# A change to a kernel

A Trainium2 kernel in raw Bass. Each change is traced through the code before it is run; then its result is given, and at the end why.

## The inputs

From the reference program:

~~~python
D_MODEL = 1024
BATCH = 1
SEQ = 128
DEPTH = 2
DEC_BATCH = 1
DEC_SEQ = 256
PAST_LEN = 128
GRID_W = 64
CHUNK = 128
Q_BLOCK = 128
SGU_GROUPS = 4
SGU_WIDTH = 256
MLA_HEADS = 4
MLA_Q_LORA = 256
MLA_KV_LORA = 128
MLA_NOPE = 64
MLA_ROPE = 32
MLA_V = 64
NA_HEADS = 4
NA_HEAD_DIM = 64
NA_WIN_ROWS = 8
NA_WIN_COLS = 16
DIFF_HEADS = 4
DIFF_QK_DIM = 64
DIFF_V_DIM = 2 * DIFF_QK_DIM
N_BRANCHES = 4
PEER_HEADS = 8
PEER_N_KEYS = 128
PEER_N_EXPERTS = PEER_N_KEYS * PEER_N_KEYS
PEER_KEY_DIM = 256
PEER_TOPK = 16
PEER_TOKEN_BLOCK = 128
ROPE_THETA = 10000.0
LN_EPS = 1e-6
NEG_BIG = -1e30
DEEPNORM_ALPHA = (2 * DEPTH) ** 0.25
DEEPNORM_BETA = (8 * DEPTH) ** -0.25
SPLITS = (SGU_WIDTH, SGU_WIDTH,
          MLA_Q_LORA, MLA_KV_LORA, MLA_ROPE,
          NA_HEADS * NA_HEAD_DIM, NA_HEADS * NA_HEAD_DIM, NA_HEADS * NA_HEAD_DIM,
          DIFF_HEADS * 2 * DIFF_QK_DIM, DIFF_HEADS * 2 * DIFF_QK_DIM, DIFF_HEADS * DIFF_V_DIM)
IN_WIDTH = sum(SPLITS)
~~~

The reference program's inputs, by name, type and shape:

~~~text
x_prompt: float32 [1, 128, 1024]
x_sample: float32 [1, 256, 1024]
cache_mla_ckv: float32 [1, 2, 128, 128]
cache_mla_krope: float32 [1, 2, 128, 32]
cache_na_k: float32 [1, 2, 128, 4, 64]
cache_na_v: float32 [1, 2, 128, 4, 64]
cache_diff_k: float32 [1, 2, 128, 4, 128]
cache_diff_v: float32 [1, 2, 128, 4, 128]
c: float32 [1, 1024]
c_ctx: float32 [1024]
w_mod: float32 [2, 1024, 6144]
b_mod: float32 [2, 6144]
w_in: float32 [2, 1024, 3232]
sgu_norm_g: float32 [2, 256]
sgu_w: float32 [2, 4, 128, 128]
sgu_b: float32 [2, 4, 128]
mla_q_norm_g: float32 [2, 256]
mla_w_uq: float32 [2, 256, 384]
mla_kv_norm_g: float32 [2, 128]
mla_w_ukv: float32 [2, 128, 512]
na_rpb: float32 [2, 4, 15, 31]
diff_lambda_q1: float32 [2, 64]
diff_lambda_k1: float32 [2, 64]
diff_lambda_q2: float32 [2, 64]
diff_lambda_k2: float32 [2, 64]
diff_norm_g: float32 [2, 128]
w_branch_a: float32 [2, 256, 1024]
w_branch_b: float32 [2, 256, 1024]
w_branch_c: float32 [2, 256, 1024]
w_branch_d: float32 [2, 512, 1024]
w_gate: float32 [2, 1024, 4096]
b_gate: float32 [2, 4096]
w_out: float32 [2, 1024, 1024]
ln1_g: float32 [2, 1024]
ln1_b: float32 [2, 1024]
peer_w_q: float32 [2, 1024, 2048]
peer_subkeys: float32 [2, 8, 2, 128, 128]
peer_u: float32 [2, 16384, 1024]
peer_v: float32 [2, 16384, 1024]
ln2_g: float32 [2, 1024]
ln2_b: float32 [2, 1024]
~~~

## The kernel

This version passes the check below. Parts that the changes do not touch are left out, as marked.

~~~python
from contextlib import ExitStack
import math
import numpy as np
import concourse.bass as bass
from concourse import mybir
F32 = mybir.dt.float32
I32 = mybir.dt.int32
U32 = mybir.dt.uint32
ALU = mybir.AluOpType
ACT = mybir.ActivationFunctionType
AX = mybir.AxisListType
P = 128
D = 1024
KD = D // P
DEPTH = 2
NT = 3
GRID_W = 64
EPS = 1e-6
ALPHA = (2 * DEPTH) ** 0.25
HEADS = 4
NOPE, ROPE, MV = 64, 32, 64
MQK = NOPE + ROPE
NA_D = 64
DQK, DV = 64, 128
PH, TOPK, NKEYS = 8, 16, 128
NEXP = NKEYS * NKEYS
KSEL = PH * TOPK
NEG_BIG = -1e30
LOWEST = -3.0e38
IN_W = 3232
AU, AV, CQ, CKV, KR, NQ, NK, NV, DQ, DK, DVO = 0, 256, 512, 768, 896, 928, 1184, 1440, 1696, 2208, 2720
C_CKV, C_KR, C_NK, C_NV, C_DK, C_DV, C_W = 0, 128, 160, 416, 672, 1184, 1696
OUT_A, OUT_B, OUT_C, OUT_D = 0, 256, 512, 768
R_SG, R_KVG, R_DG, R_LAM, R_L1G, R_W = 0, 256, 384, 512, 768, 2816
C_BM, C_BG, C_SB, C_QG, C_LI, C_LO, C_L2, COLS = 0, 48, 80, 84, 86, 88, 89, 105
K_ID, K_MA, K_IO, K_C16, K_S16, K_C32, K_S32, K_EPS, K_SU, K_W = 0, 128, 384, 400, 432, 464, 528, 592, 593, 595
W_SLOT = 1024
W_RING = 6
TT_FIRST = [0, 3, 7, 11]
B_NQ, B_NK, B_DQ, B_DK, TT_BLOCKS = 3, 5, 7, 11, 15
TT_SRC = [[CQ, CQ + 128, CKV], [NQ, NQ + 128, NK, NK + 128],
          [DQ + 128 * i for i in range(4)], [DK + 128 * i for i in range(4)]]
TT_CACHE = {0: [(2, C_CKV)], 1: [(2, C_NK), (3, C_NK + 128)], 3: [(i, C_DK + 128 * i) for i in range(4)]}
BRANCH_K = [2, 2, 2, 4]
HEAD_LAG = 2
GELU_LAG = 5
P_BUFS = 6
SMALL_UQ, SMALL_KV = 0, 1
S_UKV, S_SW = 0, 512
STAGES = [(0, (0,)), (0, (1, 2)), (1, (0,)), (1, (1, 2))]
LATENT, CONTEXT = (1, 3), (0, 2)
EXPERT_TILES = [(0, 0), (0, 1), (0, 2), (1, 0), (1, 1), (1, 2)]
TILE_NO = {lt: n for n, lt in enumerate(EXPERT_TILES)}
TILES = len(EXPERT_TILES)
TIGHT, TOGETHER = (0, 3), (4, 5)
SMALL = 8
PAIR = 2
PAIR_STEPS = KSEL // PAIR
SUM_LAG = 2
QUARTER = P // 4
V_STEPS = QUARTER
FILL = 4
FILLS = V_STEPS // FILL
Z_TOKENS = 2 * FILL * 4
Z_WORDS = QUARTER * (Z_TOKENS + 1) - 1
RINGS = 11
MORE = 10
CELLS = RINGS + MORE
PACKED = RINGS // 2 + MORE // 2
MORE_AT = 13184
def token_of(o):
    return QUARTER * (o % 4) + o // 4
M_BANKS = 6
HEAD_GROUPS = 4
HG = PH // HEAD_GROUPS
TOPK_PIECES = 15
GROUP = HG * TOPK
BEST_PIECE = 11
def spread(ap, axis, n):
    shape = list(ap.shape)
    shape[axis] = n
    return ap.broadcast_to(shape)
def heads_of(m):
    return [(i, kind, h) for kind in "BCD" for i in range(len(STAGES[m][1])) for h in range(HEADS)]
def head_step(m, w):
    heads = heads_of(m)
    scores = [("s", m, w, n) for n in range(2 if heads[w][1] == "D" else 1)] if w < len(heads) else []
    pt = [("pt", m, w - HEAD_LAG)] if 0 <= w - HEAD_LAG < len(heads) else []
    o = [("o", m, w - HEAD_LAG - 1)] if w > HEAD_LAG else []
    return scores, pt + o
def branch_items(m, b):
    ot = [("ot", m, b, k) for k in range(BRANCH_K[b])]
    out = []
    for half in range(2):
        gates = [("gate", m, b, 4 * half + n) for n in range(4)]
        products = [("br", m, b, 4 * half + n) for n in range(4)]
        if half == 0:
            out += {0: ot, 3: gates + ot}.get(b, ot + gates) + products
        else:
            out += gates + products
    if b == 3:
        out[len(out) // 2:len(out) // 2] = [("ln1_rows", m)] + [("gb", m, q) for q in range(2)]
    return out
def gates_first(m):
    return [("gate", m, 0, n) for n in range(4)]
def middle_order(m):
    heads = heads_of(m)
    per = len(heads) // 3
    for w in range(len(heads) + HEAD_LAG + 1):
        p = min(w // per, 2)
        i = w - p * per
        scores, rest = head_step(m, w)
        if i == 0:
            wait = HEAD_LAG + 1 if p else 0
            steps = per if p < 2 else per + HEAD_LAG + 1
            late = [x for x in branch_items(m, p) if x not in gates_first(m)]
            share = [[] for _ in range(steps)]
            for n, x in enumerate(late):
                share[wait + n * (steps - wait) // len(late)].append(x)
        yield from scores
        yield from share[i]
        yield from rest
def mod_stage(l):
    return CONTEXT[l]
def modt(l, j):
    return ("modt", mod_stage(l), j, l)
def mod_items(l, parts):
    out, parts = [], list(parts)
    for n, j in enumerate(parts):
        out += [("mod", mod_stage(l), j, l)] + ([modt(l, parts[n - 1])] if n else [])
    return out + [modt(l, parts[-1])]
def stage_items(m):
    l, tiles = STAGES[m]
    T = len(tiles)
    blocks = T + (m in LATENT)
    out = [("begin", m)]
    early = [("hT", m, 0, q) for q in range(2)] if m == LATENT[1] else []
    if m == CONTEXT[0]:
        out += mod_items(l, range(4))
    if not early:
        out += [("hT", m, i, q) for i in range(T) for q in range(2)]
    for j in range(7):
        for i in range(T):
            if early and (j, i) == (0, 1):
                out += [("hT", m, i, q) for q in range(2)]
            out.append(("proj", m, j, i))
        if m == CONTEXT[0]:
            out += ([modt(l, 3 + j)] if j else [])
            if j < 6:
                out += [("mod", m, 4 + j, l)]
    out += [("norms", m)] + gates_first(m)
    out += [("sgu", m, i) for i in range(T)]
    out += [("tt", m, i, g) for i in range(blocks) for g in range(4) if i < T or g in TT_CACHE]
    out += [("mq", m, i) for i in range(T)]
    out += [("kv", m, b) for b in range(blocks)]
    out += [("mqt", m, i) for i in range(T)]
    out += [("mkt", m, b) for b in range(blocks)]
    out += list(middle_order(m)) + [("outs", m)] + branch_items(m, 3)
    out += [("mix", m, j, i) for j in range(2) for i in range(T)]
    for i in range(T):
        out += [("ln1", m, i)] + [("h2T", m, i, q) for q in range(2)]
    out += [("h2", m, i, q) for i in range(T) for q in range(2)]
    under_queries = [("topk", m, 0, g, n) for g in range(T) for n in range(TOPK_PIECES)]
    under = 12
    for q in range(4):
        for c in range(4 * q, 4 * q + 4):
            out.append(("pq", m, c))
            if q:
                share = -(-len(under_queries) // under)
                out += under_queries[:share]
                del under_queries[:share]
                under -= 1
        out += [("ps", m, i, q) for i in range(T)]
    for i in range(T):
        for g in range(HEAD_GROUPS):
            for n in range(TOPK_PIECES):
                if i or g >= T:
                    out.append(("topk", m, i, g, n))
                if i and (g, n) == (0, 4) and m != LATENT[1]:
                    out.append(("xi", m, i - 1))
                if m == CONTEXT[1] and (g, n) == (2, 0):
                    out += [("first", LATENT[1])] + [("hT", LATENT[1], 0, q) for q in range(2)]
    return out + ([("xi", m, T - 1)] if m != LATENT[1] else [])
def begun(kind, m):
    if m == LATENT[1]:
        return [0] if kind == "first" else [1]
    return list(range(len(STAGES[m][1])))
def work():
    stages = [stage_items(m) for m in range(len(STAGES))]
    latent = STAGES[1][1]
    def proj(j):
        return [("proj", 1, j, i) for i in range(len(latent))]
    begin = [("begin", 1)] + [("hT", 1, i, q) for i in range(len(latent)) for q in range(2)]
    early = begin + [x for j in range(7) for x in proj(j)] + gates_first(1)
    behind = {("proj", 0, 1, 0): begin, ("outs", 0): proj(0), ("ln1", 0, 0): proj(1), ("ps", 0, 0, 3): proj(2)}
    first = stages[0].index(("ps", 0, 0, 3)) + 1
    out, late = [], stages[0][first:]
    for x in stages[0][:first]:
        out += [x] + behind.get(x, [])
    rest = proj(3) + proj(4) + proj(5) + proj(6) + mod_items(0, [10]) + mod_items(0, [11]) + gates_first(1)
    step = -(-len(late) // len(rest))
    for n, x in enumerate(rest):
        out += [x] + late[step * n:step * (n + 1)]
    ahead = mod_items(1, range(12))
    chosen = stages[1].index(("topk", 1, 1, 0, 0))
    third = [x for x in stages[1][chosen:] if x != ("xi", 1, 0)]
    for x in stages[1][:chosen]:
        if x not in early:
            out.append(x)
            share = 5 if x == ("norms", 1) else 1 if x[0] == "o" else 0
            out += ahead[:share]
            del ahead[:share]
    assert not ahead
    out += [("xi", 1, 0)]
    spread_over = [x for x in stages[2] if x[0] == "proj"]
    share = -(-len(third) // (len(spread_over) - 1))
    for x in stages[2]:
        out.append(x)
        if x in spread_over:
            out += third[:share]
            del third[:share]
    assert not third
    out += stages[3]
    assert len(out) == len(set(out)) == sum(len(x) for x in stages) + 4 + 24
    return out
WORK = work()
PLACE = {x: n for n, x in enumerate(WORK)}
def cost(x):
    T = len(STAGES[x[1]][1])
    return {"mod": 5, "modt": 1, "hT": 1, "proj": 7, "norms": 12 * T, "gate": 1.8 * T, "sgu": 1, "tt": 1,
            "mq": 2, "kv": 1, "mqt": 1, "mkt": 1, "s": 1.5, "pt": 1, "o": 1, "ot": 1, "br": 0.6 * T, "outs": 8, "gb": 1.5,
            "mix": 7, "ln1": 9, "h2T": 2, "h2": 1, "pq": 1.8 * T, "ps": 1, "topk": 1}.get(x[0], 0)
CHAIN = ("norms", "sgu", "tt", "mq", "kv", "mqt", "mkt", "outs")
def pace(x):
    return 0 if x[0] in CHAIN else cost(x)
def deal(first, last, steps, cost=cost):
    total = sum(cost(x) for x in WORK[first:last])
    out, done, n = [], 0.0, first
    for i in range(len(steps)):
        while n < last and done < total * (i + 1) / len(steps):
            done += cost(WORK[n])
            n += 1
        out.append(n)
    return out
def dots_of(n):
    out = []
    for k in range(KSEL):
        out.append(("u", n, k))
        if k % GROUP == GELU_LAG and k > GROUP:
            out.append(("gm", n, k // GROUP - 1))
    return out
def turn(n):
    return [("gm", n, HEAD_GROUPS - 1), ("xw", n), ("zf", n, 0), ("zf", n, 1)]
def sums_of(n):
    out = []
    for i in range(V_STEPS):
        b = i // FILL
        fill = [("zf", n, b + 1)] if i % FILL == 0 and 0 < b < FILLS - 1 else []
        out.append(fill + [("v", n, i)])
    return out
def by_vector(e):
    k = e % KSEL
    return k % 4 == 3 and k >= (SMALL if e >= KSEL else KSEL // 2)
SUM_NO, _sums = [], {True: 0, False: 0}
for _e in range(len(TOGETHER) * KSEL):
    SUM_NO.append(_sums[by_vector(_e)])
    _sums[by_vector(_e)] += 1
def sums_before(e, vector):
    return sum(by_vector(i) == vector for i in range(e))
def pair_steps():
    out, steps = [], len(TOGETHER) * PAIR_STEPS
    for g in range(steps + SUM_LAG):
        items = [("pv", g - SUM_LAG)] if g >= SUM_LAG else []
        items += [("pd", g)] if g < steps else []
        items += [("pe", g - 1)] if 0 < g <= steps else []
        items += [("pg", g - SUM_LAG)] if g >= SUM_LAG else []
        items += [("pw", g - 1)] if 0 < g <= steps else []
        if g >= SUM_LAG and (g - SUM_LAG + 1) % PAIR_STEPS == 0:
            items += finish_items(TOGETHER[(g - SUM_LAG) // PAIR_STEPS])
        out.append(items)
    return out
def finish_items(n):
    return ([("fsum", n)] if n in TOGETHER else []) + [("fg", n, q) for q in range(2)] + [("fin", n)] + [("fl", n, q) for q in range(4)]
def beside(dots, sums, lag):
    out = dots[:lag]
    rest = dots[lag:]
    per = -(-len(rest) // len(sums))
    for n, x in enumerate(sums):
        out += x + rest[per * n:per * (n + 1)]
    return out
def flat(groups):
    return [x for g in groups for x in g]
def part(first, last, share):
    total, done = sum(cost(x) for x in WORK[first:last]), 0.0
    for n in range(first, last):
        done += cost(WORK[n])
        if done >= total * share:
            return n
    return last
SPARE = 12
def schedule():
    at = {}
    end = len(WORK)
    def lay(items, first, last, cost=cost):
        for x, place in zip(items, deal(first, last, items, cost)):
            at.setdefault(place, []).append(x)
    def set_(items, place):
        at.setdefault(place, []).extend(items)
    for m in CONTEXT:
        n = TILE_NO[(STAGES[m][0], 0)]
        first = PLACE[("ps", 0, 0, 3)] + 1 if m == 0 else PLACE[("proj", 3, 0, 1)] + 1
        chosen = PLACE[("ps", m + 1, 1, 3)] + 1
        late = part(first, chosen, 0.6 if m else 0.65)
        dots, sums = dots_of(n), sums_of(n)
        next_dots = dots_of(n + 1)
        if m:
            set_(finish_items(n - 1), PLACE[("begin", 3)])
        lay(dots, first, late, pace if m else cost)
        set_(turn(n), late + 2)
        lay(flat(sums if m else sums[:20]), late + 3, chosen)
        two = PLACE[("topk", m + 1, 0, 3, 0)]
        if m == 0:
            lay(flat(sums[20:26]), chosen, two)
        else:
            set_(finish_items(n), chosen)
            steps = pair_steps()
            for x, place in zip(steps, deal(chosen, end, steps[:PAIR_STEPS - SPARE])):
                set_(x, place)
            set_(flat(steps[PAIR_STEPS - SPARE:]), end)
            continue
        mixed = beside(next_dots, sums[26:], 6) + finish_items(n)
        lay(mixed[:len(mixed) // 2], two, PLACE[("begin", 2)])
        set_(mixed[len(mixed) // 2:], PLACE[("begin", 2)])
        dots = dots_of(2)
        b = PLACE[("begin", 2)]
        done = PLACE[("begin", 3)]
        middle = part(b, done, 0.65)
        normed = PLACE[("norms", 2)]
        set_(turn(1), b)
        lay(flat(sums_of(1)[:12]), b + 1, normed)
        lay(dots[:6] + beside(dots[6:], sums_of(1)[12:], 6) + finish_items(1), normed, middle)
        set_(turn(2), middle + 2)
        lay(flat(sums_of(2)), middle + 3, done - 1)
    return at
def program():
    at, out = schedule(), []
    for place in range(len(WORK) + 1):
        out += at.get(place, [])
        out += WORK[place:place + 1]
    assert len(out) == len(set(out))
    where = {x: n for n, x in enumerate(out)}
    for n, (l, t) in enumerate(EXPERT_TILES):
        m = [i for i, (l_, ts) in enumerate(STAGES) if l_ == l and t in ts][0]
        i = STAGES[m][1].index(t)
        for g in range(HEAD_GROUPS):
            first = ("u", n, GROUP * g) if n not in TOGETHER else ("pd", (KSEL * TOGETHER.index(n) + GROUP * g) // PAIR)
            assert where["topk", m, i, g, TOPK_PIECES - 1] < where[first]
    alone, together = TILES - len(TOGETHER), len(TOGETHER)
    assert len(out) == len(WORK) + TILES * 7 + alone * (KSEL + HEAD_GROUPS + 1 + FILLS + V_STEPS) + together * (5 * PAIR_STEPS + 1)
    return out
PROGRAM = program()
ASKS = []
for _x in PROGRAM:
    if _x[0] == "u":
        ASKS.append(_x)
    elif _x[0] == "v":
        ASKS += [("v", _x[1], 4 * _x[2] + _c) for _c in range(4)]
    elif _x[0] == "pd":
        ASKS += [("uv", TOGETHER[PAIR * _x[1] // KSEL], (PAIR * _x[1] + _c) % KSEL) for _c in range(PAIR)]
def row_cells():
    cell, use, before, last, when = {}, {}, {}, [None] * CELLS, [-1] * CELLS
    uses = [0] * (CELLS + PACKED)
    pairs = [(2 * i, 2 * i + 1) for i in range(RINGS // 2)] + [(RINGS + 2 * i, RINGS + 2 * i + 1) for i in range(MORE // 2)]
    room = RINGS
    for at, key in enumerate(ASKS):
        if key[0] == "uv":
            c = min(range(PACKED), key=lambda i: max(when[j] for j in pairs[i]))
            taken, c = pairs[c], CELLS + c
        else:
            if key[0] == "u":
                room = RINGS if key[1] in TIGHT else CELLS
            c = min(range(room), key=lambda i: when[i])
            taken = (c,)
        uses[c] += 1
        cell[key], use[key] = c, uses[c]
        before[key] = [x for i, x in enumerate(last[j] for j in taken) if x and x not in [last[j] for j in taken[:i]]]
        for j in taken:
            last[j], when[j] = key, at
    return cell, use, before
ROW_CELL, ROW_USE, ROW_BEFORE = row_cells()
XN_NO, _made = {}, 0
for _x in WORK:
    if _x[0] in ("begin", "first"):
        for _i in begun(*_x):
            _made += 1
            XN_NO["hT", _x[1], _i] = _made
    elif _x[0] == "ln1":
        _made += 1
        XN_NO["h2T", _x[1], _x[2]] = _made
PAIR_WORK = ("pv", "pd", "pe", "pg", "pw")
EXPERT_WORK = ("u", "gm", "xw", "zf", "v", "fsum", "fg", "fin", "fl") + PAIR_WORK
FIXED_BY = {"mod": "a", "proj": "a", "gate": "a", "sgu": "v", "mq": "v", "kv": "a", "mqt": "v", "mkt": "a", "pt": "a", "ot": "a",
            "gb": "a", "o": "a", "pq": "a", "h2": "a", "br": "v", "mix": "v", "fg": "a", "fl": "v", "xi": "v", "xw": "a"}
def evacuator(x):
    kind = x[0]
    if kind in ("hT", "h2T", "ps"):
        return "av"[x[3] % 2]
    if kind == "modt":
        return "a" if x[3] or x[2] >= 10 else "v"
    if kind == "tt":
        return "v" if x[3] == 0 else "a"
    if kind == "s":
        i, what, h = heads_of(x[1])[x[2]]
        return "v" if what == "C" and x[1] in LATENT else "p"
    return FIXED_BY[kind]
NO_PSUM = ("begin", "first", "norms", "outs", "ln1_rows", "ln1", "topk", "u", "gm", "zf", "v", "fsum", "fin") + PAIR_WORK
ITEMS = [x for x in PROGRAM if x[0] not in NO_PSUM]
INDEX = {x: n for n, x in enumerate(ITEMS)}
EVAC_BY = [evacuator(x) for x in ITEMS]
EVAC_COUNT = []
_seen = {"v": 0, "a": 0, "p": 0}
for _w in EVAC_BY:
    _seen[_w] += 1
    EVAC_COUNT.append(_seen[_w])
ROWS = [x[1:] for x in WORK if x[0] == "s"]
ROW_NO = {x: n for n, x in enumerate(ROWS)}
LOCAL = {x: n - ROW_NO[(x[0], 0, 0)] for n, x in enumerate(ROWS)}
D_HEADS = [x for x in ROWS if heads_of(x[0])[x[1]][1] == "D" and x[2] == 0]
SOFT_NO = {x[0:2]: n + 1 for n, x in enumerate(x for x in ROWS if heads_of(x[0])[x[1]][1] != "D")}
C_HEADS = [x for x in ROWS if heads_of(x[0])[x[1]][1] == "C" and x[0] in LATENT]
SLOTS = []
for _x in WORK:
    _m = _x[1]
    if _x[0] == "mod":
        SLOTS += [("mod", _m, _x[3], _x[2], q) for q in range(4)]
    elif _x[0] == "proj" and _x[3] == 0:
        SLOTS += [("in", _m, _x[2], q) for q in range(4)]
    elif _x[0] == "sgu" and _x[2] == 0:
        SLOTS += [("small", _m, SMALL_KV), ("small", _m, SMALL_UQ)]
    elif _x[0] == "gate":
        SLOTS += [("gate", _m, _x[2], _x[3])]
    elif _x[0] == "br" and _x[3] % 4 == 0:
        SLOTS += [("branch", _m, _x[2], _x[3] // 4, q) for q in range(BRANCH_K[_x[2]] // 2)]
    elif _x[0] == "mix" and _x[3] == 0:
        SLOTS += [("out", _m, _x[2], q) for q in range(4)]
    elif _x[0] == "pq":
        SLOTS += [("pq", _m, _x[2])]
    elif _x[0] == "ps" and _x[2] == 0 and _x[3] % 2 == 0:
        SLOTS += [("sub", _m, _x[3] // 2)]
SLOT_OF = {s: n for n, s in enumerate(SLOTS)}
HEAD_SLOTS = W_RING + RINGS * D // W_SLOT
HEAD_LAST = SLOT_OF["pq", 0, 3]
W_PLACE, W_USE, W_BEFORE, _last = [], [], [], {}
for _n, _s in enumerate(SLOTS):
    _p = _n % (HEAD_SLOTS if _n <= HEAD_LAST else W_RING)
    W_PLACE.append(_p)
    W_USE.append(1 + W_PLACE[:-1].count(_p))
    W_BEFORE.append(_last.get(_p))
    _last[_p] = _n
PART_NO, _parts = {}, 0
for _s in SLOTS:
    if _s[0] in ("in", "out", "mod"):
        if _s[-1] < 3:
            _parts += 1
            PART_NO[_s] = _parts
def last_item(s):
    m, T = s[1], len(STAGES[s[1]][1])
    if s[0] == "mod":
        return ("mod", m, s[3], s[2])
    if s[0] == "in":
        return ("proj", m, s[2], T - 1)
    if s[0] == "small":
        return ("mq", m, T - 1) if s[2] == SMALL_UQ else ("kv", m, T - 1 + (m in LATENT))
    if s[0] == "gate":
        return s
    if s[0] == "branch":
        of = BRANCH_K[s[2]] // 2
        return ("br", m, s[2], 4 * s[3] + 4 // of * (s[4] + 1) - 1)
    if s[0] == "out":
        return ("mix", m, s[2], T - 1)
    if s[0] == "pq":
        return s
    return ("ps", m, T - 1, 2 * s[2] + 1)
PACK = ([("mod", j, q) for j in range(12) for q in range(4)] + [("in", j, q) for j in range(7) for q in range(4)]
        + [("small", q) for q in range(2)] + [("gate", b, n) for b in range(4) for n in range(8)]
        + [("branch", b, h, q) for b in range(4) for h in range(2) for q in range(BRANCH_K[b] // 2)]
        + [("out", j, q) for j in range(2) for q in range(4)] + [("pq", c) for c in range(16)] + [("sub", q) for q in range(2)])
PACK_OF = {s: n for n, s in enumerate(PACK)}
def slot_width(s):
    if s[0] == "small" and s[2] == SMALL_UQ:
        return 768
    if s[0] == "in":
        return 2 * min(512, IN_W - 512 * s[2])
    return W_SLOT
class Views:
    def __init__(self, work, words, T, base):
        latent = T == 2
        N, blocks = T * P, T + latent
        keys = blocks * P
        at = [base]
        def take(n):
            at[0] += n
            return at[0] - n
        def region(o, n):
            assert o + n <= words
            return work[:, o:o + n]
        self.T, self.N, self.blocks = T, N, blocks
        self.hT = region(take(KD * N), KD * N).rearrange("p (k n) -> p k n", k=KD)
        po = take(T * IN_W)
        self.proj = region(po, T * IN_W).rearrange("p (t n) -> p t n", t=T)
        to = take(TT_BLOCKS * keys)
        self.TT = region(to, TT_BLOCKS * keys).rearrange("p (b n) -> p b n", b=TT_BLOCKS)
        self.hold = region(to + B_DQ * keys, 2048 if latent else 256)
        self.VB = region(take(blocks * 256), blocks * 256).rearrange("p (b n) -> p b n", b=blocks)
        self.MQT = region(take(HEADS * N), HEADS * N).rearrange("p (h n) -> p h n", h=HEADS)
# ... lines 516 to 522 left out
        self.KB = region(mo + T * 384, blocks * 384).rearrange("p (b h n) -> p b h n", b=blocks, h=HEADS)
        assert T * 384 + blocks * 384 <= KD * N
        so = take(4 * N)
        self.sg = region(so, 4 * N).rearrange("p (n q) -> p n q", n=4)
        if latent:
            outT = [to, to + 2 * N, to + B_NQ * keys, to + B_DQ * keys]
            assert 4 * N <= 3 * keys
            self.nbs = region(take(768), 768).rearrange("p (r n) -> p r n", r=2)
            self.turn = self.nbs.rearrange("p r n -> p (r n)")
            extra = take(2 * 384)
            self.PB = [self.proj[:, r // 2, DQ + 384 * (r % 2):DQ + 384 * (r % 2) + 384] for r in range(4)]
            self.PB += [region(extra + 384 * r, 384) for r in range(2)]
            self.PT = [region(co + o, 384).rearrange("p (b n) -> p b n", b=3) for o in (0, C_DK)]
            bo = take(2048)
            assert bo >= MORE_AT + MORE * D and to + T * D <= HEAD_BASE
            self.bias = region(bo, 2048).rearrange("p (t h n) -> p t h n", t=2, h=HEADS)
            self.h2 = region(bo, 2048).rearrange("p (t d) -> p t d", t=2)
# ... lines 540 to 555 left out
        small = cands + 2048
        assert HG * 256 <= 1024 and (base or small + 896 <= MORE_AT)
        self.S = [region(scores + 2048 * i, 2048).rearrange("p (c n) -> p c n", c=16) for i in range(T)]
        self.cand, self.eq = region(cands, 1024), region(cands + 1024, 1024)
# ... lines 560 to 563 left out
        self.end = at[0]
        assert latent or base or self.end <= MORE_AT
M_WORDS = 25952
HEAD_BASE = 10560
def build(nc, a, outs):
    with ExitStack() as ctx:
        def sb(name, words, dt=F32):
            return ctx.enter_context(nc.sbuf_tensor(name, [P, words], dt))
        def sem(name):
            return ctx.enter_context(nc.semaphore(name))
# ... lines 574 to 589 left out
        v_experts = sb("v_experts", NT * P, I32)
        dots = sb("dots", KSEL)
        wts = sb("wts", P)
        z = sb("z", Z_WORDS)
        ring = sb("ring", RINGS * D)
        psum = ctx.enter_context(nc.psum_tensor("psum", [P, 8, 512], F32))
# ... lines 596 to 600 left out
        VIEW = [Views(work, M_WORDS, len(tiles), 0 if m else HEAD_BASE) for m, (_, tiles) in enumerate(STAGES)]
        VIEW[mod_stage(1)].modacc = z[:, 0:D].rearrange("p (c n) -> p c n", c=2)
        def row(key):
            c = ROW_CELL[key] * D
            return ring[:, c:c + D] if c < RINGS * D else work[:, MORE_AT + c - RINGS * D:MORE_AT + c - RINGS * D + D]
        def pair_of_rows(n, k):
            c = ROW_CELL["uv", n, k] - CELLS
            if c < RINGS // 2:
                return ring[:, 2 * c * D:2 * (c + 1) * D]
            c = MORE_AT + 2 * (c - RINGS // 2) * D
            return work[:, c:c + 2 * D]
        def weights(n, width):
            p = W_PLACE[n]
            if p < W_RING:
                return wring[:, p * W_SLOT:p * W_SLOT + width]
            return ring[:, (p - W_RING) * W_SLOT:(p - W_RING) * W_SLOT + width]
        def h2_of(t):
            return h2a[:, :] if t == 0 else VIEW[LATENT[0]].h2[:, t - 1, :]
# ... lines 619 to 636 left out
        def bank(name):
            return psum[:, INDEX[name] % M_BANKS, :]
        def full(eng, name):
            eng.wait_ge(psum_full, INDEX[name] + 1)
        def evacuated(eng, name):
            n = INDEX[name]
            eng.wait_ge({"v": dve_evac, "a": act_evac, "p": probs_ready}[EVAC_BY[n]], probs_count(name) if EVAC_BY[n] == "p" else EVAC_COUNT[n])
        def probs_count(name):
            return ROW_NO[name[1:]] + 1
        def all_evacuated(eng, names_):
            for who in "va":
                last = [n for n in names_ if EVAC_BY[INDEX[n]] == who]
                if last:
                    evacuated(eng, max(last, key=lambda n: INDEX[n]))
        def key_blocks(m):
            return list(range(VIEW[m].blocks))
        with nc.Block() as block:
            @block.sync
            def _(sp):
# ... lines 656 to 662 left out
                for n, s in enumerate(SLOTS):
                    if W_BEFORE[n] is not None:
                        before = SLOTS[W_BEFORE[n]]
                        if before in PART_NO:
# ... lines 667 to 679 left out
            def _(pe):
                pe.wait_ge(setup_loaded, 16 * 7)
                pe.wait_ge(silu_done, 1)
                def slot(s, k):
                    n = SLOT_OF[s]
                    pe.wait_ge(w_ready[W_PLACE[n]], 16 * W_USE[n])
                    return weights(n, slot_width(s)).rearrange("p (k n) -> p k n", k=k)
                def room(name):
                    if INDEX[name] >= M_BANKS:
                        evacuated(pe, ITEMS[INDEX[name] - M_BANKS])
                    return bank(name)
# ... lines 691 to 705 left out
                def add_pair(e):
                    n, k = TOGETHER[e // KSEL], e % KSEL
                    if k == 0:
                        pe.wait_ge(sums_free, n)
                    pe.wait_ge(got[ROW_CELL["uv", n, k]], 16 * ROW_USE["uv", n, k])
                    pe.wait_ge(diags_made, SUM_NO[e] + 1)
                    for q in range(2):
                        last = nc.tensor.matmul(psum[:, 6 + q, :], diag[:, SUM_NO[e] % SMALL, :], pair_of_rows(n, k)[:, D + 512 * q:D + 512 * (q + 1)],
                                                start=(k == 0), stop=False)
                    last.then_inc(pairs_added, 1)
                def expert_work(it):
# ... lines 717 to 719 left out
                    elif kind == "pv":
                        for e in range(PAIR * n, PAIR * (n + 1)):
                            if not by_vector(e):
                                add_pair(e)
                    elif kind == "fsum":
                        pe.wait_ge(pairs_summed, sums_before(KSEL * (TOGETHER.index(n) + 1), True))
                        for q in range(2):
                            last = nc.tensor.matmul(psum[:, 6 + q, :], ident, pair_sum[:, 512 * q:512 * (q + 1)], start=False, stop=True)
# ... lines 728 to 735 left out
                    elif kind in ("fg", "fl"):
# ... lines 737 to 739 left out
                        if kind == "fg":
                            evacuated(pe, modt(l, 11))
                        c = min(t, 1)
                        for k in range(4):
# ... lines 744 to 746 left out
                for it in PROGRAM:
# ... lines 748 to 753 left out
                    T, N = v.T, v.N
                    if kind in NO_PSUM:
                        continue
                    if kind == "mod":
                        out = room(it)
                        for q in range(4):
# ... lines 760 to 764 left out
                            last.then_inc(part_used if q < 3 else psum_full, 1)
                    elif kind == "modt":
                        j = it[2]
                        out = room(it)
# ... lines 769 to 779 left out
                    elif kind == "proj":
                        j = it[2]
                        apart = m == LATENT[1] and j == 0
                        if it[3] and not apart:
                            continue
                        mine = [it[3]] if apart else list(range(T))
# ... lines 786 to 832 left out
                    elif kind == "gb":
                        q = it[2]
                        out = room(it)
                        evacuated(pe, modt(l, 9))
                        c = min(tiles[0], 1)
                        for k in range(4):
# ... lines 839 to 907 left out
                    elif kind == "pt":
# ... lines 909 to 911 left out
                        if what == "D":
                            pe.wait_ge(weights_ready, D_HEADS.index((m, w, 0)) + 1)
                        else:
                            pe.wait_ge(probs_ready, ROW_NO[(m, w, 0)] + 1)
# ... lines 916 to 980 left out
            def _(act):
                act.wait_ge(setup_loaded, 16 * 7)
                nc.scalar.activation(silu, silu, ACT.Silu).then_inc(silu_done, 1)
                def taken(ins):
                    return ins.then_inc(act_evac, 1)
                sq, psq = [0], [0]
                def square_roots(width, scale):
                    sq[0] += 1
                    act.wait_ge(sq_in, sq[0])
                    nc.scalar.activation(stat[:, 16:16 + width], stat[:, 0:width], ACT.Sqrt,
                                         bias=consts[:, K_EPS:K_EPS + 1], scale=scale).then_inc(sq_out, 1)
                def expert_work(it):
# ... lines 993 to 1017 left out
                    elif kind == "u" and it[2] % GROUP == GROUP - 1:
                        g = it[2] // GROUP
                        act.wait_ge(dots_ready, KSEL * n + it[2] + 1)
                        d = dots[:, g * GROUP:(g + 1) * GROUP]
                        nc.scalar.activation(d, d, ACT.Gelu).then_inc(gelu_ready, 1)
                    elif kind == "xw":
# ... lines 1024 to 1039 left out
                    elif kind == "fg":
                        q = it[2]
                        if n in TOGETHER:
                            act.wait_ge(pair_sums, TOGETHER.index(n) + 1)
                        if 2 * n + q:
                            act.wait_ge(sums_scaled, 2 * n + q)
# ... lines 1046 to 1051 left out
                def shift_scale(it, sh, sc):
                    kind, m, i, q = it
                    l, tiles = STAGES[m]
                    c = min(tiles[0], 1)
                    full(act, it)
                    evacuated(act, modt(l, 3 if kind == "hT" else 9))
                    for k in range(4):
                        n = 4 * q + k
                        last = nc.scalar.activation(VIEW[m].hT[:, n, i * P:(i + 1) * P], bank(it)[:, k * P:(k + 1) * P], ACT.Identity,
                                                    bias=modT[l][:, sh + n, c:c + 1], scale=modT[l][:, sc + n, c:c + 1])
                    taken(last)
                for it in PROGRAM:
# ... lines 1064 to 1069 left out
                    T, N = v.T, v.N
                    if kind == "begin":
                        if m in CONTEXT:
                            if m:
                                full(act, ("ps", m - 1, len(STAGES[m - 1][1]) - 1, 3))
                            act.dma_start(rows[:, :], a["rows"][l:l + 1, 0:R_L1G].broadcast_to([P, R_L1G])).then_inc(rows_in, 16)
                        square_roots(len(begun(kind, m)), 1.0)
                    elif kind == "first":
                        square_roots(len(begun(kind, m)), 1.0)
                    elif kind in ("hT", "h2T"):
                        if it[3] == 0:
                            shift_scale(it, *((0, 8) if kind == "hT" else (24, 32)))
                    elif kind == "mod":
                        full(act, it)
                        if it[2] > 1:
                            full(act, modt(it[3], it[2] - 2))
                        elif l:
                            act.wait_ge(cols_ready, DEPTH)
                        taken(nc.scalar.copy(v.modacc[:, it[2] % 2, :], bank(it)))
                    elif kind == "modt" and EVAC_BY[INDEX[it]] == "a":
                        full(act, it)
                        j = it[2]
# ... lines 1092 to 1096 left out
                    elif kind == "proj":
# ... lines 1098 to 1100 left out
                        taken(nc.scalar.activation(v.proj[:, i, 512 * j:512 * j + width], bank(it)[:, 0:width], ACT.Gelu if j == 0 else ACT.Copy))
                    elif kind == "norms":
                        if m in LATENT:
                            full(act, ("xi", m - 1, 0))
# ... lines 1105 to 1115 left out
                    elif kind == "gate":
# ... lines 1117 to 1123 left out
                        elif i == 0:
                            act.wait_ge(cols_ready, DEPTH)
                            evacuated(act, modt(l, 9))
                            if m == CONTEXT[1]:
                                act.wait_ge(experts_ready, HEAD_GROUPS * (TILE_NO[(0, 2)] + 1))
# ... lines 1129 to 1147 left out
                    elif kind == "s":
# ... lines 1149 to 1155 left out
                        if what == "C" and m in LATENT:
                            src, scale = v.nbs[:, C_HEADS.index((m, w, 0)) % 2, 0:nk], 1.0
                        else:
                            src, scale = bank(it)[:, 0:nk], (MQK if what == "B" else 64) ** -0.5
# ... lines 1160 to 1188 left out
                    elif kind == "o":
# ... lines 1190 to 1192 left out
                        full(act, it)
                        if w == 0 and m not in LATENT:
                            act.wait_ge(stored, 16 * 6 * (l + 1))
                        if what == "D":
# ... lines 1197 to 1204 left out
                    elif kind == "ps" and it[3] % 2 == 0:
                        i, q = it[2:]
                        full(act, it)
                        taken(nc.scalar.copy(v.S[i][:, 4 * q:4 * q + 4, :], bank(it).rearrange("p (c n) -> p c n", n=P)))
                    elif kind == "topk" and it[4] == BEST_PIECE:
                        t = tiles[it[2]]
                        act.wait_ge(best_ready, HEAD_GROUPS * TILE_NO[(l, t)] + it[3] + 1)
# ... lines 1212 to 1214 left out
            def _(dve):
                dve.wait_ge(setup_loaded, 16 * 7)
                steps = [0]
                def step(ins):
                    steps[0] += 1
                    ins.then_inc(dve_step, 1)
                def sync():
                    dve.wait_ge(dve_step, steps[0])
                def link(ins):
                    step(ins)
                    sync()
                def taken(ins):
                    return ins.then_inc(dve_evac, 1)
                sq, psq = [0], [0]
                def roots(width):
                    sync()
                    sq[0] += 1
                    dve.sem_inc(sq_in, 1)
                    dve.wait_ge(sq_out, sq[0])
                    link(nc.vector.reciprocal(stat[:, 32:32 + width], stat[:, 16:16 + width]))
                bn = stat[:, 160:256]
                def mean_var(slot_, src, width):
                    nb = (width + 511) // 512
                    part = bn[:, 12 * (slot_ % 3):12 * (slot_ % 3) + 6 * nb]
                    for i in range(nb):
                        step(nc.vector.bn_stats(part[:, 6 * i:6 * i + 6], src[:, i * (width // nb):(i + 1) * (width // nb)]))
                    sync()
                    link(nc.vector.bn_aggr(bn[:, 36 + 2 * slot_:38 + 2 * slot_], part))
                    step(nc.vector.tensor_copy(stat[:, slot_:slot_ + 1], bn[:, 37 + 2 * slot_:38 + 2 * slot_]))
                def dot(n, k):
                    l, t = EXPERT_TILES[n]
                    if k == 0:
                        m = [n_ for n_, (l_, ts) in enumerate(STAGES) if l_ == l and t in ts][0]
                        evacuated(dve, ("h2", m, STAGES[m][1].index(t), 0))
                        evacuated(dve, ("h2", m, STAGES[m][1].index(t), 1))
                    if k % GROUP == 0 and n:
                        dve.wait_ge(wts_ready, HEAD_GROUPS * (n - 1) + k // GROUP + 1)
                    key = ("u", n, k)
                    dve.wait_ge(got[ROW_CELL[key]], 16 * ROW_USE[key])
                    nc.vector.tensor_tensor_reduce(row(key), row(key), h2_of(t), 1.0, 0.0, ALU.mult, ALU.add,
                                                   dots[:, k:k + 1]).then_inc(dots_ready, 1)
                def dot_pair(e):
                    n, k = TOGETHER[e // KSEL], e % KSEL
                    l, t = EXPERT_TILES[n]
                    if k == 0:
                        i = STAGES[LATENT[1]][1].index(t)
                        evacuated(dve, ("h2", LATENT[1], i, 0))
                        evacuated(dve, ("h2", LATENT[1], i, 1))
# ... lines 1263 to 1281 left out
                def weigh(n, g):
                    t = EXPERT_TILES[n][1]
                    gt = gates[:, t * KSEL + g * GROUP:t * KSEL + (g + 1) * GROUP]
                    dve.wait_ge(gates_ready, HEAD_GROUPS * n + g + 1)
                    dve.wait_ge(gelu_ready, HEAD_GROUPS * n + g + 1)
                    if n == 0 and g == HEAD_GROUPS - 1:
                        full(dve, modt(1, 11))
                        nc.vector.memset(z[:, :], 0.0).then_inc(z_clear, 1)
                    nc.vector.tensor_tensor(gt, gt, dots[:, g * GROUP:(g + 1) * GROUP], ALU.mult).then_inc(wts_ready, 1)
                def expert_work(it):
                    kind, n = it[0:2]
# ... lines 1293 to 1309 left out
                    if kind == "fg":
                        q = it[2]
                        if q == 0 and n in TOGETHER:
                            dve.wait_ge(pair_sums, TOGETHER.index(n) + 1)
                        elif q == 0:
                            dve.wait_ge(rows_added, V_STEPS * (n + 1))
# ... lines 1316 to 1345 left out
                def normalised(m, i, k):
                    nc.vector.tensor_scalar(VIEW[m].xn[:, i, :], x[:, STAGES[m][1][i], :], bn[:, 36 + 2 * k:37 + 2 * k], stat[:, 32 + k:33 + k],
                                            ALU.subtract, ALU.mult).then_inc(xn_ready, 1)
                def shift_scale(it, sh, sc):
                    kind, m, i, q = it
                    l, tiles = STAGES[m]
                    c = min(tiles[0], 1)
                    full(dve, it)
                    evacuated(dve, modt(l, 3 if kind == "hT" else 9))
                    for k in range(4):
                        n = 4 + k
                        last = nc.vector.tensor_scalar(VIEW[m].hT[:, n, i * P:(i + 1) * P], bank(it)[:, k * P:(k + 1) * P],
                                                       modT[l][:, sc + n, c:c + 1], modT[l][:, sh + n, c:c + 1], ALU.mult, ALU.add)
                    taken(last)
                def rotate(dst, src, t, groups, half, kc, ks, hold):
                    cs = spread(consts[:, kc + (t - 1) * half:kc + t * half].unsqueeze(1), 1, groups)
                    sn = spread(consts[:, ks + (t - 1) * half:ks + t * half].unsqueeze(1), 1, groups)
                    x1, x2 = src[:, :, 0:half], src[:, :, half:2 * half]
                    bufs = [hold[:, i * groups * half:(i + 1) * groups * half].rearrange("p (g n) -> p g n", g=groups) for i in range(4)]
                    for b_, (u, w) in zip(bufs, [(x1, cs), (x2, sn), (x2, cs), (x1, sn)]):
                        step(nc.vector.tensor_tensor(b_, u, w, ALU.mult))
                    sync()
                    step(nc.vector.tensor_tensor(dst[:, :, 0:half], bufs[0], bufs[1], ALU.subtract))
                    return nc.vector.tensor_tensor(dst[:, :, half:2 * half], bufs[2], bufs[3], ALU.add)
                def norms(m):
                    v, (l, tiles) = VIEW[m], STAGES[m]
                    T = v.T
# ... lines 1373 to 1397 left out
                    sync()
                    if m not in LATENT:
                        dve.sem_inc(new_ready, 1)
                    else:
# ... lines 1402 to 1420 left out
                def ln1(m, i):
                    v, (l, tiles) = VIEW[m], STAGES[m]
                    xt = x[:, tiles[i], :]
                    if i == 0:
                        dve.wait_ge(ln1_in, 16 * (m + 1))
                    mean_var(0, xt, D)
                    roots(1)
                    link(nc.vector.scalar_tensor_tensor(out=xt, in0=xt, scalar=bn[:, 36:37], in1=v.ln1[:, 0:D], op0=ALU.subtract, op1=ALU.mult))
                    link(nc.vector.scalar_tensor_tensor(out=xt, in0=xt, scalar=stat[:, 32:33], in1=v.ln1[:, D:2 * D], op0=ALU.mult, op1=ALU.add))
                    mean_var(0, xt, D)
                    roots(1)
                    normalised(m, i, 0)
# ... lines 1433 to 1507 left out
                for it in PROGRAM:
# ... lines 1509 to 1514 left out
                    T, N = v.T, v.N
                    if kind in ("begin", "first"):
                        mine = begun(kind, m)
                        if l:
# ... lines 1519 to 1522 left out
                        for k, i in enumerate(mine):
                            normalised(m, i, k)
                    elif kind == "modt" and EVAC_BY[INDEX[it]] == "v":
                        j, l_ = it[2:]
                        full(dve, it)
                        taken(nc.vector.tensor_tensor(modT[l_][:, 4 * j:4 * j + 4, :], bank(it)[:, 0:8].rearrange("p (n c) -> p n c", c=2),
                                                      spread(cols[:, l_, C_BM + 4 * j:C_BM + 4 * j + 4].unsqueeze(2), 2, 2), ALU.add))
                    elif kind in ("hT", "h2T"):
                        if it[3] == 1:
                            shift_scale(it, *((0, 8) if kind == "hT" else (24, 32)))
                    elif kind == "norms":
                        norms(m)
                    elif kind == "sgu":
                        i = it[2]
# ... lines 1537 to 1550 left out
                    elif kind == "mq":
# ... lines 1552 to 1562 left out
                        dst = v.MQ[:, i, :].rearrange("p (h n) -> p h n", h=HEADS)
                        if m not in LATENT:
                            taken(nc.vector.tensor_copy(dst, src))
                        else:
                            if i:
                                evacuated(dve, ("mq", m, i - 1))
                            step(nc.vector.tensor_copy(dst[:, :, 0:NOPE], src[:, :, 0:NOPE]))
                            taken(rotate(dst[:, :, NOPE:MQK], src[:, :, NOPE:MQK], tiles[i], HEADS, 16, K_C16, K_S16, v.turn))
                    elif kind == "mqt":
                        i = it[2]
# ... lines 1573 to 1579 left out
                    elif kind == "s":
# ... lines 1581 to 1586 left out
                        if what == "C" and m in LATENT:
                            c = C_HEADS.index((m, w, 0))
                            if c >= 2:
                                dve.wait_ge(probs_ready, ROW_NO[C_HEADS[c - 2]] + 1)
# ... lines 1591 to 1655 left out
                    elif kind == "ps" and it[3] % 2:
                        i, q = it[2:]
                        full(dve, it)
                        taken(nc.vector.tensor_copy(v.S[i][:, 4 * q:4 * q + 4, :], bank(it).rearrange("p (c n) -> p c n", n=P)))
                    elif kind == "topk":
                        if it[4] == 0:
                            choosing[it[1:4]] = top_experts(*it[1:4])
# ... lines 1663 to 1668 left out
            def _(pool):
                pool.wait_ge(setup_loaded, 16 * 7)
                for key in ASKS:
# ... lines 1672 to 1674 left out
                    if what != "v":
                        if j % GROUP == 0:
                            pool.wait_ge(experts_ready, HEAD_GROUPS * n + j // GROUP + 1)
                        index = experts[:, n % 2 * KSEL + j:n % 2 * KSEL + j + 1]
                    else:
                        if j == 0:
                            evacuated(pool, ("xi", m, STAGES[m][1].index(t)))
                        index = v_experts[:, t * P + token_of(j):t * P + token_of(j) + 1]
                    for was, b, i in ROW_BEFORE[key]:
                        if was == "u":
# ... lines 1685 to 1687 left out
                        else:
                            e = KSEL * TOGETHER.index(b) + i
                            pool.wait_ge(pairs_summed if by_vector(e) else pairs_added, SUM_NO[e] + 1)
                    dst = pair_of_rows(n, j) if what == "uv" else row(key)
                    pool.indirect_dma_start(dst, None, a["peer_" + what],
                                            bass.IndirectOffsetOnAxis(ap=index, axis=0)).then_inc(got[ROW_CELL[key]], 16)
_OUTS = [(1, 128, 1024), (1, 256, 1024), (2, 128, 128), (2, 128, 32), (2, 128, 256), (2, 128, 256), (2, 128, 512), (2, 128, 512)]
_SHAPES = [(1, 128, 1024), (1, 256, 1024), (1, 2, 128, 128), (1, 2, 128, 32), (1, 2, 128, 4, 64), (1, 2, 128, 4, 64),
           (1, 2, 128, 4, 128), (1, 2, 128, 4, 128)]
def shape_constants():
# ... lines 1698 to 1703 left out
    c[:, K_MA:K_MA + 256] = np.tile(np.where(inside, 0.0, NEG_BIG), (2, 4))
# ... lines 1705 to 1718 left out
    def put(key, block):
        pack[:, PACK_OF[key], :, 0:block.shape[-1]] = block
    def rows_of(w, col, width, k0, nk):
        block = w[:, k0 * P:(k0 + nk) * P, col:col + width].reshape(DEPTH, nk, P, width)
        return block.transpose(0, 2, 1, 3).reshape(DEPTH, P, nk * width)
# ... lines 1724 to 1742 left out
def layouts(v):
# ... lines 1744 to 1751 left out
    cols = cat([colT(v["b_mod"], 48), colT(v["b_gate"], 32), v["sgu_b"].transpose(0, 2, 1), colT(v["mla_q_norm_g"], 2), fixed,
                colT(v["ln2_g"], 8), colT(v["ln2_b"], 8)], 2)
    flat = lambda w: w[0].reshape(DEPTH, P, -1)
    cache = cat([flat(v[n]) for n in ("cache_mla_ckv", "cache_mla_krope", "cache_na_k", "cache_na_v", "cache_diff_k", "cache_diff_v")], 2)
    q = np.arange(2 * P)
    r, c = q // GRID_W, q % GRID_W
# ... lines 1758 to 1769 left out
def kernel(**inputs):
    import concourse.bacc as _bacc
    from concourse.bass_utils import run_bass_kernel_spmd as _run
    nc = _bacc.Bacc("TRN2", target_bir_lowering=False, num_devices=1)
    arrays = {f"in_{n}": w for n, w in layouts({k: np.asarray(w) for k, w in inputs.items()}).items()}
    a = {n[3:]: nc.dram_tensor(n, w.shape, F32, kind="ExternalInput").ap() for n, w in arrays.items()}
    outs = [nc.dram_tensor(f"out_{i}", s, F32, kind="ExternalOutput").ap() for i, s in enumerate(_OUTS)]
    build(nc, a, outs)
    r = _run(nc, [arrays], core_ids=[0])
    return tuple(r.results[0][f"out_{i}"].reshape(s) for i, s in enumerate(_SHAPES))
~~~

## The check

Each version is built for the chip and then run in the instruction-level simulator with its race detector on. The run must end, and the outputs must be finite and agree with the reference within bounds. A version can fail by a data race, a semaphore race, a deadlock, NaN or inf, wrong values, a read of memory that it has not written, or a refusal by the build. The simulator fills memory that was never written with NaN and refuses most reads of bytes that still belong to an earlier tile.

## Change 1, to the kernel above

~~~diff
--- before.py
+++ after.py
@@ -207,20 +207,13 @@
     for x in stages[1][:chosen]:
         if x not in early:
             out.append(x)
-            share = 5 if x == ("norms", 1) else 1 if x[0] == "o" else 0
+            share = 5 if x == ("norms", 1) else 2 if x[0] == "o" else 0
             out += ahead[:share]
             del ahead[:share]
     assert not ahead
     out += [("xi", 1, 0)]
-    spread_over = [x for x in stages[2] if x[0] == "proj"]
-    share = -(-len(third) // (len(spread_over) - 1))
-    for x in stages[2]:
-        out.append(x)
-        if x in spread_over:
-            out += third[:share]
-            del third[:share]
-    assert not third
-    out += stages[3]
+    normed = stages[2].index(("norms", 2))
+    out += stages[2][:normed] + third + stages[2][normed:] + stages[3]
     assert len(out) == len(set(out)) == sum(len(x) for x in stages) + 4 + 24
     return out
 WORK = work()
@@ -298,6 +291,7 @@
             return n
     return last
 SPARE = 12
+AHEAD = 33
 def schedule():
     at = {}
     end = len(WORK)
@@ -310,17 +304,16 @@
         n = TILE_NO[(STAGES[m][0], 0)]
         first = PLACE[("ps", 0, 0, 3)] + 1 if m == 0 else PLACE[("proj", 3, 0, 1)] + 1
         chosen = PLACE[("ps", m + 1, 1, 3)] + 1
-        late = part(first, chosen, 0.6 if m else 0.65)
+        late = part(first, chosen, 0.6)
         dots, sums = dots_of(n), sums_of(n)
-        next_dots = dots_of(n + 1)
         if m:
             set_(finish_items(n - 1), PLACE[("begin", 3)])
         lay(dots, first, late, pace if m else cost)
         set_(turn(n), late + 2)
-        lay(flat(sums if m else sums[:20]), late + 3, chosen)
+        lay(flat(sums if m else sums[:26]), late + 3, chosen)
         two = PLACE[("topk", m + 1, 0, 3, 0)]
         if m == 0:
-            lay(flat(sums[20:26]), chosen, two)
+            lay(flat(sums[26:]), chosen, two)
         else:
             set_(finish_items(n), chosen)
             steps = pair_steps()
@@ -328,16 +321,16 @@
                 set_(x, place)
             set_(flat(steps[PAIR_STEPS - SPARE:]), end)
             continue
-        mixed = beside(next_dots, sums[26:], 6) + finish_items(n)
-        lay(mixed[:len(mixed) // 2], two, PLACE[("begin", 2)])
-        set_(mixed[len(mixed) // 2:], PLACE[("begin", 2)])
+        b, normed, done = (PLACE[x] for x in (("begin", 2), ("norms", 2), ("begin", 3)))
+        chosen = PLACE[("topk", 1, 1, 0, 0)]
+        dots = dots_of(1)
+        lay(dots[:AHEAD], two, b)
+        set_(finish_items(0), b)
+        lay(dots[AHEAD:], b + 1, chosen)
+        set_(turn(1), chosen)
+        lay(flat(sums_of(1)[:12]), chosen, normed)
+        middle = part(normed, done, 0.6)
         dots = dots_of(2)
-        b = PLACE[("begin", 2)]
-        done = PLACE[("begin", 3)]
-        middle = part(b, done, 0.65)
-        normed = PLACE[("norms", 2)]
-        set_(turn(1), b)
-        lay(flat(sums_of(1)[:12]), b + 1, normed)
         lay(dots[:6] + beside(dots[6:], sums_of(1)[12:], 6) + finish_items(1), normed, middle)
         set_(turn(2), middle + 2)
         lay(flat(sums_of(2)), middle + 3, done - 1)
~~~

### Trace

1. The hunks in order.
 - `work()`, share 1 to 2 per "o" of stage 1: the layer-1 `mod`/`modt` items move earlier. This touches `modacc` (words 0..1023 of `z`), the weight slots and the PSUM banks in rotation.
 - `work()`, `third`: the topk pieces of stage 1's second tile, plus `("xi",1,1)`, move from between stage 2's `proj` items to one block after its `proj` items and before `("norms",2)`.
 - `AHEAD = 33`: a new constant.
 - `schedule()`, m = 0: `late` goes to 0.6, and sums of tile 0 are split at 26, with the rest before `two`.
 - `schedule()`, tail: dots of tile 1 are 33 before `begin 2` and the rest over stage 2's projections. `turn(1)` moves to `chosen`, 12 sums follow, and `middle` is measured from `normed`.

2. The `ahead` count. `mod_items(1, range(12))` gives 24 items: 5 go at `norms` and 19 remain. Stage 1 has 24 heads, hence 24 "o" items. At 2 each, the list empties at the 10th "o", so `assert not ahead` holds. The order stays mod0, mod1, modt0, mod2, modt1 and so on. `full(act, modt(it[3], it[2] - 2))` therefore still names an earlier item before a half of `modacc` is rewritten.

3. Does `z` get cleared too early, or does its clear wait on something later in program order? In `weigh`, `gm(0,3)` has `full(dve, modt(1, 11))` followed by the memset. If `modt(1,11)` came after `gm(0,3)` in PROGRAM, DVE would block before finishing the work that other engines need.
 Costs from `first` for stage 0's tail: proj(2) 14, proj(3..6) 56, two mods with modts 12, gates 14.4, topk 45; total 141.4.
 Stage 1 remainder: 49 for norms to mkt, 72 for ahead, 96 for heads, 106.8 for three branches, 8 for outs, 45.4 for branch 3 with gb, 28 for mix, 30 for ln1/h2T/h2, 57.6 for pq, 8 for ps, 30 for topk; 530.8.
 Total 672.2. At 0.6 `late` stands at 403.3, which is 261.9 into stage 1.

4. `modt(1,11)` follows the 10th "o", at w = 12. Before it: 49 + 72, 13 scores at 1.5 = 19.5, 11 pt, 10 o, branch 0's 26, and about 16 of branch 1. That is about 204, below 261.9, so it lies ahead of `turn(0)` at `late + 2`. With one per "o" it would have come near 283, behind the new `late`; the two edits belong together. The wait closes.

5. Builder asserts on topk before the first dot. For tile 0, 131 dot items over 403 put u(0,32) near 101, while group 1 ends near 64. u(0,64) is near 203 and u(0,96) later, past all 141.4. For tile 1, `dots[:33]` is u0..u32 (the first `gm` comes at k = 37). These need groups 0 and 1, which run under the queries; `two` is `topk(1,0,3,0)`. u64 and u96 come after `begin 2`, when groups 2 and 3 are done. For tile 2, dots start at `normed`, after all of `third`. All hold.

6. Item count. Tile 0: `sums[:26]` plus `sums[26:]`, all dots, turn, finish. Tile 1: 33 plus the rest, turn, 12 sums plus the rest, finish. Tile 2 is unchanged in content. No item is lost or repeated, so the length assert keeps its value.

7. The moved `third` against memory: stage 2's `proj` evacuations on ACT used to follow ACT's topk pieces, which wait on `best_ready`. Now all seven run with no such wait. Do they overwrite scores still in use?
 `VIEW[2]` has base 0 and T = 1: hT 0..1023, proj 1024..4255.
 The line that sets `scores` is left out. However, `small = cands + 2048` and `small + 896 <= MORE_AT` = 13184 cap it. With hT 2048 plus queries 16 × 256 = 4096, a start of 6144 gives 6144 + 4096 + 2048 + 896 = 13184 exactly. That strongly suggests S at 6144..10239, clear of 4255. Since the lines are omitted this is inference, though the constant matching exactly is good support.

8. Could stage 2's projections overwrite queries that PE still reads? ACT's `begin` does `full(act, ("ps", m - 1, ..., 3))`, so the last score matmul is complete before ACT goes on to those projections. Its completion covers the earlier ones: the Trainium skill's TensorE page states that matmuls complete in program order.

9. TT (4256..6175) and VB of stage 2 may meet S. They are written after `norms(2)`, whose ACT part needs DVE's root values, and DVE reaches norms after `third`. ACT also passes tile 2's topk pieces first, and the printed `experts_ready` wait for stage 2 asks for 12, that is, tile 2 complete. The bodies of `norms` are left out.

10. `begin 2` needs x of tile 0. `set_(finish_items(0), b)` puts fg, fin, fl before `WORK[b]`, and tile 0's sums end by `two`. `first` of stage 3 needs tile 1: `finish_items(1)` lies before `middle`, at 60% of about 290, whereas `first` comes with roughly 30 left.

11. Gather cells. u(1) takes MORE cells (13184 upward) first, with `when` −1. Its gate is still `experts_ready >= 5`. Now v(0) precedes every u(1), so v(0) stays in the 11 ring cells. v(1) waits on `evacuated(pool, ("xi",1,0))`, placed before stage 2; v(2) on `("xi",1,1)`, inside `third`. `VIEW[2].end <= MORE_AT` is asserted. `row_cells` recomputes `ROW_BEFORE` from the new order, and Pool waits on each former user before gathering.

12. `experts` alternates by `n % 2`. Tile 2 writes the half of tile 0, whose dots DVE has long consumed after `got`. Tile 3 writes tile 1's half in stage 2, after dots(1), which end at `chosen`. `dots` reuse is held by `wts_ready`, with `turn(1)` before dots(2).

13. PSUM and weights. ITEMS, EVAC_COUNT, SLOTS, W_BEFORE and PART_NO are rebuilt from the new PROGRAM and WORK; `room` waits for the item six earlier. Banks 6 and 7 go from tile 0 to tile 1 only after `finish_items(0)`. `add_rows` is left out, so its wait is not quoted.

14. Forecast: no wait points forward and no printed buffer is overwritten early. The riskiest access is stage 2's projections beside the live scores, closed by the layout sum of 13184; the next is the `z` clear, closed by `modt(1,11)` at 204 against 262. A pass is expected, with the left-out layout lines as the remaining doubt.

Verdict before the run: it passes the check (chance of passing: 81 in 100).

### Result

The version deadlocked.

~~~text
DeadlockException: Deadlock detected!
simulate(): machine quiescent with 31 timeline(s) still parked — deadlock:
  Core 0: PE waits for SP, SP waits for PE.
  Core 0: PE is stuck at I-2887 (Matmult, kernel.py:757): w_ready1 (Sem107) is 336 and must be >= 352. SP I-465 (DMACopy, kernel.py:665) would add 16, but SP is stuck at it; 46 more instructions would add to it.
  Core 0: SP is stuck at I-465 (DMACopy, kernel.py:665): psum_full (Sem102) is 270 and must be >= 274. PE I-2894 (Matmult, kernel.py:757) would add 1, but comes 5 instructions after I-2887, where PE is stuck
~~~

## Trying a fix

PE stands in a `mod` matmul for use 22 of weight place 1; SP stands before an earlier refill, because `psum_full` is 270 and 274 is asked. Recounted from `middle_order(1)`: branch 0's `br` 4 falls in step w = 5, `br` 5 and 6 in w = 6, `br` 7 in w = 7. With 2 items after each "o", `mod` 5 follows w = 5 and `mod` 6 follows w = 6. The branch slot A is then followed by four slots of `mod` 5 and A+5, A+6 of `mod` 6. `W_RING = 6` puts A+6 in A's place, which `last_item` frees only at `br` 7, item 273: after `mod` 6 (270), `modt` 5 and a score. The `2 if x[0] == "o"` edit set it off. A repair can put `br` 7 before `mod` 6; postponing one "o" share suffices and keeps the last `modt` early. Branch 1's `br` runs contain no `mod`.

~~~diff
--- before.py
+++ after.py
@@ -208,5 +208,5 @@
         if x not in early:
             out.append(x)
-            share = 5 if x == ("norms", 1) else 2 if x[0] == "o" else 0
+            share = 5 if x == ("norms", 1) else {3: 0, 4: 4}.get(x[2], 2) if x[0] == "o" else 0
             out += ahead[:share]
             del ahead[:share]
~~~

The share of `("o", 1, 3)` moves behind `("o", 1, 4)`, whose step has already issued `br` 7. A is then free before A+6 is needed, and only `mod` 5 lies inside that run. The item order stays, so each half of `modacc` is still guarded; the list still empties at the tenth "o", and `modt(1, 11)` stays before `turn(0)`. What remains is a second fault in the moved topk pieces or left-out waits that the early stop hid; the printed waits show none. Chance of passing: 86 in 100.

The patched version passed the check.

The run confirms that postponing one "o" share breaks the cycle; the patched version was not run on a chip. One sentence of the try is wrong: SP does not stand before an earlier refill. The message says that I-465, at which SP is stuck, would itself add the missing 16, so SP stands at the very refill that PE awaits, A+6. The line of SP that waits for the last use of a branch block is left out; that it waits for `br` 7 is read from `last_item` and from the 274 in the message, which is item 273 plus one. The patch cures the fault: `mod` 6 now stands behind `br` 7, and the dense share, the topk block and the earlier `late` (0.6 in place of 0.65) all stay. It gives up only the even spread, since two `mod` items now run together after `("o", 1, 4)`. No run tested the other hunks alone. No printed assert checks the ring's order.

## Why change 1 failed

A refill of a weight place waits for the last use of the block in it, so in PE's order that last use must precede the first use of the next slot in that place. Past `HEAD_LAST`, as here, that is the slot six later. The rule comes from `W_BEFORE`, `last_item` and `W_RING = 6`.

Before the change, one item after each "o" left a single `mod`, four slots, between `br` 4 and `br` 7 of branch 0, and the ring held. A chip would hang too: the Trainium skill's page on debugging hangs names an unsatisfiable set of semaphore waits as a cause.

The trace in hindsight. Step 13 went wrong. It said that "ITEMS, EVAC_COUNT, SLOTS, W_BEFORE and PART_NO are rebuilt" and took rebuilding for safety, testing only the PSUM banks. `SLOTS` follows the order of `WORK` and enters each weight block at or before its first use, while the refill waits for its last use. Rebuilding `W_BEFORE` cannot ensure that a predecessor's last use comes before the item that needs the new slot.

Step 2 had the density in hand and checked only that the list empties and that the `modacc` halves are read before they are rewritten. Spreading the 14 branch items over eight steps by `n * (steps - wait) // len(late)` would have shown two `mod` items inside one branch slot's life.

Step 4's "about 16" for branch 1 recounts to 18.8, making about 206; its ordering still holds. Its remark that the two edits belong together missed that the denser share itself breaks the ring. Step 14's "no wait points forward" is false: SP's wait for `br` 7 does. The patched version keeps both edits and moves one share.

To carry over. When work that takes weight slots is packed more densely into a stream, count the slots allocated between each block's first and last use; a new slot that reuses its place before that last use makes PE and the loader wait on each other.
